# MLP Strassen up-projection: spreading the down-operand preparation over later blocks, and full-height low halves in the attention logits

A Trainium2 kernel in Tile, reviewed for correctness before it was run.

## The reference

~~~python
import math
import jax, jax.numpy as jnp
from jax import lax
import numpy as np
D_MODEL = 2048
BATCH = 1
SEQ = 512
DEPTH = 1
HEAD_DIM = 64
MIX_WIDTH = D_MODEL
SWA_WIDTH = 3 * MIX_WIDTH // 8
SWA_HEADS = SWA_WIDTH // HEAD_DIM
SWA_KV_HEADS = SWA_HEADS // 3
SWA_GROUP = SWA_HEADS // SWA_KV_HEADS
WINDOW = 128
SWA_BLOCK = 128
REL_BUCKETS = 32
REL_MAX_DIST = 128
GLA_WIDTH = 3 * MIX_WIDTH // 8
GLA_HEADS = 4
GLA_DV = GLA_WIDTH // GLA_HEADS
GLA_DK = GLA_DV // 2
GLA_LOWRANK = 16
GLA_CHUNK = 64
GATE_NORMALIZER = 16.0
GATE_LOG_MIN = -1.0
SB_WIDTH = MIX_WIDTH - SWA_WIDTH - GLA_WIDTH
SB_HEADS = SB_WIDTH // HEAD_DIM
SB_BLOCK = 128
D_FF = 4 * D_MODEL
RMS_EPS = 1e-6
NEG_INF = -1e30
PROJ_SIZES = (
    SWA_WIDTH, SWA_KV_HEADS * HEAD_DIM, SWA_KV_HEADS * HEAD_DIM,
    GLA_HEADS * GLA_DK, GLA_HEADS * GLA_DK, GLA_WIDTH, GLA_WIDTH, GLA_LOWRANK,
    SB_WIDTH, SB_WIDTH, SB_WIDTH,
)
PROJ_WIDTH = sum(PROJ_SIZES)
kernel_name = 'hybrid_swa_gla_stickbreak_block'
def rmsnorm(x, gain, eps=RMS_EPS):
    xf = x.astype(jnp.float32)
    y = xf * lax.rsqrt(jnp.mean(xf * xf, axis=-1, keepdims=True) + eps)
    return (y * gain.astype(jnp.float32)).astype(x.dtype)
def t5_causal_bucket(dist):
    max_exact = REL_BUCKETS // 2
    is_small = dist < max_exact
    ratio = jnp.log(jnp.maximum(dist, 1).astype(jnp.float32) / max_exact) / math.log(REL_MAX_DIST / max_exact)
    large = max_exact + (ratio * (REL_BUCKETS - max_exact)).astype(jnp.int32)
    large = jnp.minimum(large, REL_BUCKETS - 1)
    return jnp.where(is_small, dist, large)
def swa_sink_attention(q, k, v, sinks, rel_bias):
    B, S = q.shape[:2]
    nb = S // SWA_BLOCK
    qb = q.reshape(B, nb, SWA_BLOCK, SWA_KV_HEADS, SWA_GROUP, HEAD_DIM)
    kb = k.reshape(B, nb, SWA_BLOCK, SWA_KV_HEADS, HEAD_DIM)
    vb = v.reshape(B, nb, SWA_BLOCK, SWA_KV_HEADS, HEAD_DIM)
    pad = ((0, 0), (1, 0), (0, 0), (0, 0), (0, 0))
    kw = jnp.concatenate([jnp.pad(kb, pad)[:, :-1], kb], axis=2)
    vw = jnp.concatenate([jnp.pad(vb, pad)[:, :-1], vb], axis=2)
    logits = jnp.einsum('bnqhgd,bnkhd->bnhgqk', qb, kw).astype(jnp.float32) * (HEAD_DIM ** -0.5)
    qpos = jnp.arange(SWA_BLOCK) + SWA_BLOCK
    kpos = jnp.arange(2 * SWA_BLOCK)
    dist = qpos[:, None] - kpos[None, :]
    in_window = (dist >= 0) & (dist < WINDOW)
    key_abs = jnp.arange(nb)[:, None] * SWA_BLOCK - SWA_BLOCK + kpos[None, :]
    mask = in_window[None, :, :] & (key_abs >= 0)[:, None, :]
    bias = rel_bias.astype(jnp.float32)[t5_causal_bucket(jnp.maximum(dist, 0))]
    bias = bias.transpose(2, 0, 1).reshape(SWA_KV_HEADS, SWA_GROUP, SWA_BLOCK, 2 * SWA_BLOCK)
    logits = jnp.where(mask[None, :, None, None], logits + bias[None, None], NEG_INF)
    sink_col = jnp.broadcast_to(
        sinks.astype(jnp.float32).reshape(1, 1, SWA_KV_HEADS, SWA_GROUP, 1, 1),
        logits.shape[:-1] + (1,))
    probs = jax.nn.softmax(jnp.concatenate([logits, sink_col], axis=-1), axis=-1)[..., :-1]
    out = jnp.einsum('bnhgqk,bnkhd->bnqhgd', probs.astype(v.dtype), vw)
    return out.reshape(B, S, SWA_HEADS * HEAD_DIM)
def gla_chunked(q, k, v, log_gate):
    B, S, H, dk = q.shape
    dv = v.shape[-1]
    n = S // GLA_CHUNK
    f32 = jnp.float32
    q = (q.astype(f32) * dk ** -0.5).reshape(B, n, GLA_CHUNK, H, dk)
    k = k.astype(f32).reshape(B, n, GLA_CHUNK, H, dk)
    v = v.astype(f32).reshape(B, n, GLA_CHUNK, H, dv)
    b = jnp.cumsum(log_gate.reshape(B, n, GLA_CHUNK, H, dk), axis=2)
    b_last = b[:, :, -1:]
    q_dec = q * jnp.exp(b)
    k_inv = k * jnp.exp(-b)
    k_end = k * jnp.exp(b_last - b)
    causal = jnp.tril(jnp.ones((GLA_CHUNK, GLA_CHUNK), dtype=bool))
    scores = jnp.where(causal, jnp.einsum('bnthk,bnshk->bnhts', q_dec, k_inv), 0.0)
    o_intra = jnp.einsum('bnhts,bnshv->bnthv', scores, v)
    d_state = jnp.einsum('bnshk,bnshv->bnhkv', k_end, v)
    decay = jnp.exp(b_last[:, :, 0])
    def step(state, inp):
        dec, ds = inp
        return dec[..., None] * state + ds, state
    init = jnp.zeros((B, H, dk, dv), f32)
    _, s_prev = lax.scan(step, init, (decay.swapaxes(0, 1), d_state.swapaxes(0, 1)))
    s_prev = s_prev.swapaxes(0, 1)
    o_inter = jnp.einsum('bnthk,bnhkv->bnthv', q_dec, s_prev)
    return (o_intra + o_inter).reshape(B, S, H, dv)
def stick_breaking_attention(q, k, v):
    B, S, H, D = q.shape
    nb = S // SB_BLOCK
    qb = q.reshape(B, nb, SB_BLOCK, H, D).swapaxes(0, 1)
    kpos = jnp.arange(S)
    scale = D ** -0.5
    def block(args):
        q_blk, i = args
        z = jnp.einsum('bqhd,bshd->bhqs', q_blk, k).astype(jnp.float32) * scale
        qpos = i * SB_BLOCK + jnp.arange(SB_BLOCK)
        strict = kpos[None, :] < qpos[:, None]
        log_beta = jax.nn.log_sigmoid(z)
        log_1m_beta = jnp.where(strict, jax.nn.log_sigmoid(-z), 0.0)
        between = lax.cumsum(log_1m_beta, axis=3, reverse=True) - log_1m_beta
        w = jnp.where(strict, jnp.exp(log_beta + between), 0.0)
        return jnp.einsum('bhqs,bshd->bqhd', w.astype(v.dtype), v)
    out = lax.map(block, (qb, jnp.arange(nb)))
    return out.swapaxes(0, 1).reshape(B, S, H * D)
def token_mixing(h, w_in, sinks, rel_bias, gla_gate_w, gla_gate_b, gla_norm,
                 swa_out_norm, sb_out_norm, w_out):
    B, S, _ = h.shape
    proj = h @ w_in
    split_at = np.cumsum(PROJ_SIZES)[:-1].tolist()
    aq, ak, av, bq, bk, bv, br, blr, cq, ck, cv = jnp.split(proj, split_at, axis=-1)
    out_a = swa_sink_attention(
        aq.reshape(B, S, SWA_HEADS, HEAD_DIM),
        ak.reshape(B, S, SWA_KV_HEADS, HEAD_DIM),
        av.reshape(B, S, SWA_KV_HEADS, HEAD_DIM), sinks, rel_bias)
    out_a = rmsnorm(out_a, swa_out_norm)
    gate_pre = (blr @ gla_gate_w + gla_gate_b).astype(jnp.float32)
    log_gate = jnp.maximum(jax.nn.log_sigmoid(gate_pre) / GATE_NORMALIZER, GATE_LOG_MIN)
    o_b = gla_chunked(
        bq.reshape(B, S, GLA_HEADS, GLA_DK),
        bk.reshape(B, S, GLA_HEADS, GLA_DK),
        bv.reshape(B, S, GLA_HEADS, GLA_DV),
        log_gate.reshape(B, S, GLA_HEADS, GLA_DK))
    o_b = rmsnorm(o_b, gla_norm).reshape(B, S, GLA_WIDTH).astype(h.dtype)
    out_b = o_b * jax.nn.silu(br)
    out_c = stick_breaking_attention(
        cq.reshape(B, S, SB_HEADS, HEAD_DIM),
        ck.reshape(B, S, SB_HEADS, HEAD_DIM),
        cv.reshape(B, S, SB_HEADS, HEAD_DIM))
    out_c = rmsnorm(out_c, sb_out_norm)
    mixed = jnp.concatenate([out_a, out_b, out_c], axis=-1)
    return mixed @ w_out
def squared_relu_mlp(h, w1, w2):
    return jnp.square(jax.nn.relu(h @ w1)) @ w2
def setup_inputs(seed: int = 0) -> dict:
    key = jax.random.key(seed)
    ks = jax.random.split(key, 15)
    f32 = jnp.float32
    def nrm(k, shape, scale):
        return jax.random.normal(k, shape, f32) * scale
    def gain(k, shape):
        return 1.0 + 0.05 * jax.random.normal(k, shape, f32)
    return {
        'x': nrm(ks[0], (BATCH, SEQ, D_MODEL), 1.0),
        'norm_mix': gain(ks[1], (DEPTH, D_MODEL)),
        'w_in': nrm(ks[2], (DEPTH, D_MODEL, PROJ_WIDTH), D_MODEL ** -0.5),
        'swa_sinks': nrm(ks[3], (DEPTH, SWA_HEADS), 0.5),
        'rel_bias': nrm(ks[4], (REL_BUCKETS, SWA_HEADS), 0.5),
        'gla_gate_w': nrm(ks[5], (DEPTH, GLA_LOWRANK, GLA_HEADS * GLA_DK), GLA_LOWRANK ** -0.5),
        'gla_gate_b': nrm(ks[6], (DEPTH, GLA_HEADS * GLA_DK), 0.1),
        'gla_norm': gain(ks[7], (DEPTH, GLA_DV)),
        'swa_out_norm': gain(ks[8], (DEPTH, SWA_WIDTH)),
        'sb_out_norm': gain(ks[9], (DEPTH, SB_WIDTH)),
        'w_out': nrm(ks[10], (DEPTH, MIX_WIDTH, D_MODEL), MIX_WIDTH ** -0.5),
        'norm_mlp': gain(ks[11], (DEPTH, D_MODEL)),
        'w_mlp_in': nrm(ks[12], (DEPTH, D_MODEL, D_FF), D_MODEL ** -0.5),
        'w_mlp_out': nrm(ks[13], (DEPTH, D_FF, D_MODEL), D_FF ** -0.5),
        'norm_final': gain(ks[14], (D_MODEL,)),
    }
def reference(x, norm_mix, w_in, swa_sinks, rel_bias, gla_gate_w, gla_gate_b, gla_norm,
              swa_out_norm, sb_out_norm, w_out, norm_mlp, w_mlp_in, w_mlp_out, norm_final):
    for l in range(DEPTH):
        h = rmsnorm(x, norm_mix[l])
        x = x + token_mixing(h, w_in[l], swa_sinks[l], rel_bias, gla_gate_w[l], gla_gate_b[l],
                             gla_norm[l], swa_out_norm[l], sb_out_norm[l], w_out[l])
        h = rmsnorm(x, norm_mlp[l])
        x = x + squared_relu_mlp(h, w_mlp_in[l], w_mlp_out[l])
    return rmsnorm(x, norm_final)
_drawn_inputs = setup_inputs
def setup_inputs(seed=0):
    import zlib
    import numpy as np
    out = dict(_drawn_inputs(seed))
    spreads = {}
    factors = {'swa_sinks': 5.782,
     'gla_gate_b': 4.081,
     'gla_norm': 10.212,
     'sb_out_norm': 7.697,
     'swa_out_norm': 4.263,
     'norm_mlp': 2.99}
    for name, (base, spread) in spreads.items():
        noise = np.random.default_rng([zlib.crc32(name.encode()), seed]).standard_normal(out[name].shape)
        drawn = base * np.exp(spread * noise) if base else spread * noise
        out[name] = __import__('jax').numpy.asarray(drawn.astype(out[name].dtype))
    for name, factor in factors.items():
        out[name] = (out[name] * factor).astype(out[name].dtype)
    return out
~~~

## The kernel before

This version passed the check below.

Parts that the change does not touch are left out, as marked.

~~~python
import math
from contextlib import ExitStack, nullcontext
import numpy as np
import concourse.bass as bass
import concourse.tile as tile
from concourse import mybir
from concourse._compat import with_exitstack
F32 = mybir.dt.float32
F32R = mybir.dt.float32r
BF16 = mybir.dt.bfloat16
I32 = mybir.dt.int32
AF = mybir.ActivationFunctionType
ALU = mybir.AluOpType
AX = mybir.AxisListType
P = 128
SEQ = 512
NT = SEQ // P
DM = 2048
DFF = 8192
HD = 64
SWA_H = 12
SWA_KV = 4
GLA_H = 4
DK = 96
DV = 192
LR = 16
SB_H = 8
EPS = 1e-6
NEG = -1e30
O_AQ, O_AK, O_AV = 0, 768, 1024
O_BQ, O_BK, O_BV, O_BR, O_LR = 1280, 1664, 2048, 2816, 3584
O_CQ, O_CK, O_CV = 3600, 4112, 4624
# ... lines 33 to 54 left out
def trunk(ctx, tc, x, norm_mix, w_in, sinks, rel_bias, gate_w, gate_b, gla_norm,
          swa_norm, sb_norm, w_out, norm_mlp, w1, w2, norm_final, hconst, honehot, out):
    nc = tc.nc
    V, S, G, T = nc.vector, nc.scalar, nc.gpsimd, nc.tensor
    S.preload_act_table_set("natural_log_exp_and_others")
    cst = ctx.enter_context(tc.tile_pool(name="cst", bufs=1))
    wp = ctx.enter_context(tc.tile_pool(name="wp", bufs=2))
    tp4 = ctx.enter_context(tc.tile_pool(name="tp4", bufs=4))
    sm = ctx.enter_context(tc.tile_pool(name="sm", bufs=4))
    dp = ctx.enter_context(tc.tile_pool(name="dp", bufs=1, space=bass.MemoryType.DRAM))
    pg = ctx.enter_context(tc.tile_pool(name="pg", bufs=4, space=bass.MemoryType.PSUM))
    pz = ctx.enter_context(tc.tile_pool(name="pz", bufs=4, space=bass.MemoryType.PSUM))
    def bcast(src, n, parts=P):
        return src.rearrange("(o n) -> o n", o=1).broadcast_to([parts, n])
    ident = cst.tile([P, P], F32, name="ident")
    nc.sync.dma_start(ident, hconst[:, 0:P])
    mhalf = cst.tile([P, 4], F32, name="mhalf")
    V.memset(mhalf, -0.5)
    def rsqrt_mean(ss, n, width):
        v = sm.tile([P, n], F32, tag=f"v{n}", name="v")
        V.tensor_scalar(out=v, in0=ss, scalar1=1.0 / width, scalar2=EPS, op0=ALU.mult, op1=ALU.add)
        r = sm.tile([P, n], F32, tag=f"r{n}", name="r")
# ... lines 77 to 81 left out
    def weights(segs, first=True):
        parts = []
        with tc.high_priority() if first else nullcontext():
            raw = wp.tile([P, 4, 512], F32, tag="raw", name="raw", bufs=2)
# ... lines 86 to 90 left out
            for half in range(2):
                part = raw[:, 2 * half : 2 * half + 2]
                hi = wp.tile([P, 2, 512], F32R, tag="whi", name="whi", bufs=3)
                lo = wp.tile([P, 2, 512], F32R, tag="wlo", name="wlo", bufs=3)
# ... lines 95 to 97 left out
        return parts
    def products(ps, stat, mov, first, last):
        (sh, sl), (mh, ml) = stat, mov
        T.matmul(ps, lhsT=sh, rhs=mh, start=first, stop=False)
        T.matmul(ps, lhsT=sh, rhs=ml, start=False, stop=False)
        T.matmul(ps, lhsT=sl, rhs=mh, start=False, stop=last)
    def gemm_block(groups, acts, orient, evac, ahead=None):
        banks = []
        ng = len(groups)
        for gi, segs in enumerate(groups):
            wt = ahead(gi) if ahead else weights(segs)
            ah, al = acts[gi]
            for j in range(4):
                if gi == 0:
                    banks.append(pg.tile([P, 512], F32, tag="acc", name="acc"))
                js = slice(j * P, (j + 1) * P)
                for k in range(4):
                    wh, wl = wt[k // 2]
                    kk = k % 2
                    first = gi == 0 and k == 0
                    last = gi == ng - 1 and k == 3
                    if orient == "A":
                        products(banks[j], (ah[:, k, js], al[:, k, js]), (wh[:, kk], wl[:, kk]), first, last)
                    else:
                        products(banks[j], (wh[:, kk, js], wl[:, kk, js]), (ah[:, k], al[:, k]), first, last)
                if gi == ng - 1:
                    evac(j, banks[j])
    nbank = [4]
    def bank(name):
        if nbank[0] < 0:
            if name != "Y":
                return pg.tile([P, 512], F32, tag="acc", name=name)
            nbank[0] = 4
        ring = [(pg, "acc")] * 4 + [(pz, "z")] * 4
        pool, tag = ring[nbank[0] % 8]
        nbank[0] += 1
        return pool.tile([P, 512], F32, tag=tag, name=name)
    def add(out_, a, b, eng=G):
        eng.tensor_tensor(out=out_, in0=a, in1=b, op=ALU.add)
    def sub(out_, a, b, eng=G):
        eng.tensor_tensor(out=out_, in0=a, in1=b, op=ALU.subtract)
    ORDER = ("A11", "S1", "S2", "A12", "S3", "S4", "A22")
    ORDER0 = ("A11", "A12", "S1", "S2", "S4", "S3", "A22")
    def t_operands(quad, order, ahead=True, before=None):
        b11, b12, b21, b22 = ([quad(i, j, h) for h in range(2)] for i in (1, 2) for j in (1, 2))
        shape = [P, b11[0].shape[1], b11[0].shape[2]]
        def diff(o, a, b):
            for h in range(2):
                sub(o[h], a[h], b[h], V)
        src = {"A11": b11, "S1": b12, "S2": b12, "A12": b21, "S3": b11, "S4": b22, "A22": b21}
        for p in order:
            if before:
                before(p)
            with tc.high_priority() if ahead else nullcontext():
                res = []
                for half in src[p]:
                    hi = wp.tile(shape, F32R, tag="whi", name="whi", bufs=3)
                    lo = wp.tile(shape, F32R, tag="wlo", name="wlo", bufs=3)
                    S.activation(hi, half, AF.Copy)
                    V.tensor_tensor(out=lo, in0=half, in1=hi.bitcast(F32), op=ALU.subtract)
                    res.append((hi, lo))
                if p == "A11":
                    diff(b12, b12, b11)
                elif p == "S1":
                    diff(b12, b22, b12)
                elif p == "S2":
                    diff(b11, b12, b11)
                if p == max("S2", "A12", key=order.index):
                    diff(b21, b21, b12)
            yield p, res
    def raw_tiles(srcs, more):
        res = []
        with tc.high_priority():
            for i, ap in enumerate(srcs):
                raw = (wp, more)[i // 2].tile([P, 4, 512], F32, tag="raw", name="raw", bufs=2)
                nc.sync.dma_start(raw, ap.rearrange("(k p) n -> p k n", p=P))
                res.append(raw)
        return res
    def strassen(quad, sops, mm, nb, after, order=ORDER, before=None, by_rows=False, ahead=True):
        X = Y = Z = None
        for p, wt in t_operands(quad, order, ahead, before):
            if p == "A11":
                X = dst = [bank("X") for _ in range(nb)]
            elif p == "S1":
                Z = dst = [bank("Z") for _ in range(nb)]
            elif p == "A12":
                Y = dst = [bank("Y") for _ in range(nb)]
            else:
                dst = Z if p == "S4" else X
            starts = p in ("A11", "S1", "A12")
            for us in ((0,), (1,)) if by_rows and p == order[-1] else ((0, 1),):
                for h in range(2):
                    mm(dst, sops[p], wt[h], h, h == 0 and starts, us)
                after(p, X, Y, Z, us)
    ph1 = ExitStack()
    hp = ph1.enter_context(tc.tile_pool(name="hp", bufs=4, side="right"))
    pre = ExitStack()
    so = pre.enter_context(tc.tile_pool(name="so", bufs=1))
    px = ExitStack()
    xp = px.enter_context(tc.tile_pool(name="xp", bufs=1))
    def new_h(name):
        return (hp.tile([P, 4, 512], F32R, tag="hh", name=name + "h"),
                hp.tile([P, 4, 512], F32R, tag="hl", name=name + "l"))
    def t4k(name, shape):
        return tp4.tile(list(shape), F32, tag="t", name=name)
    def sa(name, shape=(P, 512), dt=F32):
        return ps.tile(list(shape), dt, tag="sa", name=name, bufs=6)
    def sb(name, shape=(P, 384), dt=F32):
        return p0.tile(list(shape), dt, tag="sb", name=name, bufs=6)
    def own(tag, bufs, name, shape=(P, 512), dt=F32):
        pool = ps if tag in ("raw2", "qkh", "v", "bias") else p0 if tag == "bqk" else pr if tag == "stage" else p1
        return pool.tile(list(shape), dt, tag=tag, name=name, bufs=bufs)
    def raw2(name):
        return own("raw2", 3, name)
    def qkh(name, shape=(P, 512), dt=F32):
        return own("qkh", 6, name, shape, dt)
    def stage(name):
        return own("stage", 3, name)
    def cv_stage(name):
        return so.tile([P, 512], F32, tag="cv", name=name, bufs=3)
    def values(name):
        return own("v", 2, name, (P, NT, HD))
    def junk():
        return tp4.tile([P, 512], BF16, tag="junk", name="junk", bufs=2)
    def kgroups(cols):
        return [[w_in[g * 512 : (g + 1) * 512, a:b] for a, b in cols] for g in range(4)]
    gT = cst.tile([P, 16], F32, name="gT")
    nc.sync.dma_start(gT, norm_mix)
    hT = [new_h(f"hT{q}") for q in range(4)]
    ssq = sm.tile([P, NT, 4], F32, tag="ssq", name="ssq")
    cv_groups = kgroups([(O_CV, O_CV + 512)])
    cv_weights = {}
    for q in range(4):
        xs = []
        for t in range(NT):
            xt = xp.tile([P, 512], F32, tag="xt", name="xt", bufs=16)
# ... lines 234 to 237 left out
        for a in range(4):
            tp = pz.tile([P, 512], F32, tag="z", name="tp")
# ... lines 240 to 247 left out
    ss4 = sm.tile([P, NT], F32, tag="ss4", name="ss4")
    V.reduce_sum(ss4, ssq, axis=AX.X)
    rt = cst.tile([P, NT], F32, name="rt")
    V.tensor_copy(rt, rsqrt_mean(ss4, NT, DM))
    R = cst.tile([P, SEQ], F32, name="R")
    ones = t4k("ones", (P, P))
    V.memset(ones, 1.0)
    def spread_rows():
        rp_ = pz.tile([P, 512], F32, tag="z", name="rps")
# ... lines 257 to 261 left out
    dmix = {k: dp.tile([SEQ, w], F32, name=f"dmix{k}") for k, w in ((1536, 512), (0, 512), (512, 256), (768, 256), (1024, 512))}
# ... lines 263 to 281 left out
    def ev_cols(dst):
# ... lines 283 to 286 left out
        return f
    def pipeline(items, stages, between=None):
        state = [dict() for _ in items]
        for step in range(len(items) + len(stages) - 1):
# ... lines 291 to 297 left out
    QS = HD ** -0.5
    dcv = dp.tile([SEQ, 512], F32, name="dcv")
    dcq, dck = ([dp.tile([P, SEQ], F32, name=f"{n}{j}") for j in range(4)] for n in ("dcq", "dck"))
    def cv_ahead(gi):
        return cv_weights[gi] if gi in cv_weights else weights(cv_groups[gi])
    def h_operands(g):
# ... lines 304 to 307 left out
        def whole(name):
            t = tp4.tile([P, 4, 256], F32, tag="t", name=name)
# ... lines 310 to 312 left out
        def parts(name, t):
            hi, lo = (so.tile([P, 4, 256], F32R, tag="s", name=n, bufs=8) for n in ("sh", "sl"))
# ... lines 315 to 330 left out
    bdram = dp.tile([SWA_H, P, 384], F32, name="bdram")
    def t5_bias():
        rb = so.tile([33, SWA_H], F32, name="rb")
        nc.sync.dma_start(rb[0:32], rel_bias)
        V.memset(rb[32:33], 1.0)
        oh = so.tile([33, 384], F32, name="oh")
        nc.sync.dma_start(oh, honehot)
        bps = pz.tile([P, 512], F32, tag="z", name="bps")
        T.matmul(bps[:SWA_H, :384], lhsT=rb, rhs=oh, start=True, stop=True)
        bv_sb = so.tile([SWA_H, 384], F32, name="bv_sb")
# ... lines 341 to 345 left out
    so2 = pre.enter_context(tc.tile_pool(name="so2", bufs=1, reuse_waits="tile"))
    hops.append(h_operands(1))
    cqk = [so2.tile([P, 4, 512], F32, name=f"cqk{n}") for n in range(2)]
    for g in range(2):
        sops = hops[g]
        raws = raw_tiles([w_in[k : k + 512, c : c + 512] for k in (g * 1024, g * 1024 + 512) for c in (O_CQ, O_CK)], so2)
        def quad(i, j, h):
            return raws[2 * (i - 1) + j - 1][:, 2 * h : 2 * h + 2]
        def mm(dst, s, wt, h, start, rows):
            (sh, sl, _), (wh, wl) = s, wt
            for u in rows:
                for j in range(2):
                    js = slice((2 * u + j) * P, (2 * u + j + 1) * P)
                    o = dst[u][:, j * 256 : (j + 1) * 256]
                    for k in range(2):
# ... lines 361 to 363 left out
                        T.matmul(o, lhsT=wl[:, k, js], rhs=sh[:, kc], start=False, stop=h == 1 and k == 1, skip_group_check=True)
        def after(p, X, Y, Z, rows):
            bk, th, nh, first = {"A11": (X, 0, 0, 1), "S1": (Z, 1, 1, 1), "S2": (X, 0, 1, 1), "A12": (Y, 0, 0, 0),
                                 "S3": (X, 1, 1, 0), "S4": (Z, 0, 1, 0), "A22": (X, 1, 0, 1)}[p]
# ... lines 368 to 374 left out
            if g and p in ("S4", "A22"):
                for u in rows:
                    for j in (2 * u, 2 * u + 1):
                        a = cqk[nh][:, j]
                        (V if p == "A22" else G).tensor_tensor(out=a, in0=a, in1=R, op=ALU.mult)
                        nc.sync.dma_start((dcq, dck)[nh][j], a)
        strassen(quad, sops, mm, 2, after, (ORDER0, ORDER)[g], by_rows=g == 1)
        if g == 0:
            spread_rows()
            t5_bias()
    pre.close()
    p0 = ph1.enter_context(tc.tile_pool(name="p0", bufs=1, reuse_waits="tile"))
    ps = ph1.enter_context(tc.tile_pool(name="ps", bufs=1, reuse_waits="tile"))
    pr = ph1.enter_context(tc.tile_pool(name="pr", bufs=1, reuse_waits="tile"))
    p1 = ph1.enter_context(tc.tile_pool(name="p1", bufs=1, reuse_waits="tile"))
    con = p1.tile([P, 2 * P + 2], F32, name="con")
# ... lines 391 to 396 left out
    identb = p0.tile([P, P], BF16, name="identb")
    negb = p0.tile([P, P], BF16, name="negb")
    V.tensor_copy(identb, ident)
    V.tensor_copy(negb, negf)
    sinkb = ps.tile([P, SWA_H], F32, name="sinkb")
    nc.sync.dma_start(sinkb, bcast(sinks, SWA_H))
    ggla = p1.tile([P, DV], F32, name="ggla")
    nc.sync.dma_start(ggla, bcast(gla_norm, DV))
    gw2 = p1.tile([33, 384], F32, name="gw2")
# ... lines 406 to 408 left out
    def twice(src):
        raw = raw2("raw2")
        for u in range(2):
            nc.sync.dma_start(raw[u * HD : (u + 1) * HD], src)
        return raw
    def split_q(raw):
        qh = qkh("qh", dt=F32R)
        S.activation(qh, raw, AF.Copy, scale=QS)
        hi = slice(HD, P)
        V.scalar_tensor_tensor(out=qh[hi], in0=raw[hi], scalar=QS, in1=qh[hi].bitcast(F32),
                               op0=ALU.mult, op1=ALU.subtract)
        return qh
    def split_k(raw):
        kh = qkh("kh", dt=F32R)
        kl = qkh("kl", (HD, 512), F32R)
        S.activation(kh, raw, AF.Copy)
        V.tensor_tensor(out=kl, in0=raw[:HD], in1=kh[:HD].bitcast(F32), op=ALU.subtract)
        return kh, kl
    def qk(z, qh, qs, k, ks, last=True):
        kh, kl = k
        T.matmul(z, lhsT=qh[:, qs], rhs=kh[:, ks], start=True, stop=False, skip_group_check=True)
        T.matmul(z, lhsT=qh[:HD, qs], rhs=kl[:, ks], start=False, stop=last, skip_group_check=True)
    hd, oC = {}, {}
    oc = [t4k("oc", (P, 2, 512)) for _ in range(2)]
    def sb_load(st, h, i):
        if i == 0:
            rows = slice(h % 2 * HD, h % 2 * HD + HD)
            v = values("cv")
            hd[h] = [twice(dcq[h // 2][rows]), twice(dck[h // 2][rows]), v]
            nc.sync.dma_start(v, dcv[:, h * HD : (h + 1) * HD].rearrange("(j p) d -> p j d", p=P))
    def sb_split(st, h, i):
        if i == 0:
            q, k, v = hd[h]
            hd[h] = split_q(q), split_k(k), v
    def sb_logits(st, h, i):
        n = (i + 1) * P
        m = max(n, 256)
        z = st["z"] = pz.tile([P, 512], F32, tag="z", name="z")
        qh, k, _ = hd[h]
        qk(z[:, :m], qh, slice(i * P, n), k, slice(0, m), False)
        T.matmul(z[:, i * P : n], lhsT=identb, rhs=negb, start=False, stop=True, skip_group_check=True)
        e = st["e"] = sa("e")
        S.activation(e[:, :n], z[:, :n], AF.Abs)
        S.activation(e[:, :n], e[:, :n], AF.Exp, scale=-1.0)
        S.activation(e[:, :n], e[:, :n], AF.Ln, bias=1.0)
    def sb_weights(st, h, i):
        n = (i + 1) * P
        z, e = st["z"], st["e"]
        V.scalar_tensor_tensor(out=e[:, :n], in0=z[:, :n], scalar=0.0, in1=e[:, :n], op0=ALU.max, op1=ALU.add)
        c = st["c"] = sa("c")
        rev = slice(n - 1, None, -1)
        V.tensor_tensor_scan(out=c[:, rev], data0=e[:, rev], data1=e[:, rev],
                             initial=0.0, op0=ALU.add, op1=ALU.bypass)
        V.tensor_tensor(out=c[:, :n], in0=z[:, :n], in1=c[:, :n], op=ALU.subtract)
        S.activation(c[:, :n], c[:, :n], AF.Exp)
    def sb_transpose(st, h, i):
        n = (i + 1) * P
        tp = pz.tile([P, 512], F32, tag="z", name="wtp")
# ... lines 467 to 470 left out
    def sb_values(st, h, i):
        u = h % 2
        if i == 0 and u == 0:
            oC[h // 2] = pz.tile([P, 512], F32, tag="z", name="oC")
# ... lines 475 to 488 left out
    ss = sm.tile([P, NT], F32, tag="ss4", name="ss4")
# ... lines 490 to 496 left out
    dsil = [dp.tile([P, 768], F32, name=f"dsil{t}") for t in range(NT)]
    dav = dp.tile([SEQ, 256], F32, name="dav")
# ... lines 499 to 524 left out
    lps = pz.tile([P, 512], F32, tag="z", name="lps")
# ... lines 526 to 529 left out
    blr = p0.tile([33, 512], F32, tag="blr", name="blr")
    V.memset(blr[32:33], 1.0)
    V.tensor_tensor(out=blr[0:32], in0=lps[0:32], in1=R[0:32], op=ALU.mult)
    dbc = [[dp.tile([P, 512], F32, name=f"dbc{i}{t}") for t in range(NT)] for i in range(3)]
# ... lines 534 to 550 left out
    def gl_gates(st, t):
        ts = slice(t * P, (t + 1) * P)
        zp = pz.tile([P, 512], F32, tag="z", name="gate")
# ... lines 554 to 560 left out
        bp = pz.tile([P, 512], F32, tag="z", name="bcum")
# ... lines 562 to 567 left out
        lp = pz.tile([P, 512], F32, tag="z", name="blater")
# ... lines 569 to 572 left out
        dec = st["dec"] = sm.tile([P, 8], F32, tag="dec", name="dec")
        S.activation(dec[:DK], lp[:DK, 384:392], AF.Exp)
        G.tensor_tensor(out=ke, in0=st["bk"], in1=ke, op=ALU.mult)
    def gl_scores(st, t):
        if t:
            load_v(st, t)
        for nm in ("qd", "ki"):
            tp = pz.tile([P, 512], F32, tag="z", name="gtp")
# ... lines 581 to 584 left out
        sp = pz.tile([P, 512], F32, tag="z", name="sp")
# ... lines 586 to 593 left out
    def gl_values(st, t):
# ... lines 595 to 598 left out
        for c in range(2):
# ... lines 600 to 604 left out
            new = tp4.tile([DK, 768], F32, tag="t1", name="st", bufs=2)
            for pr, vt in enumerate(st["bv"]):
                dsp = pz.tile([P, 512], F32, tag="z", name="dsp")
# ... lines 608 to 621 left out
        ssb = sm.tile([P, GLA_H], F32, tag="ssb", name="ssb")
        ob = []
        os = [pz.tile([P, 512], F32, tag="z", name="oB") for _ in range(2)]
# ... lines 625 to 663 left out
    daqk = [[dp.tile([P, SEQ], F32, name=f"daqk{half}{j}") for j in range(4)] for half in range(2)]
    def aqk_block(half):
        gemm_block(kgroups([(O_AK + 128 * half, O_AK + 128 * half + 128), (O_AQ + 384 * half, O_AQ + 384 * half + 384)]),
                   hT, "W", ev_cols(daqk[half]))
# ... lines 668 to 690 left out
    def sw_logits(st, h, ip):
        if h % 2 == 0 and ip == 0:
            sw[h // 2] = [sm.tile([P, NT, 2], F32, tag=n, name=n, bufs=3) for n in ("mx", "nm", "den")]
        mx, nm, den = sw[h // 2]
        qh, bias = qb[h]
        z = pz.tile([P, 512], F32, tag="z", name="z")
        L = st["L"] = sa("L")
# ... lines 698 to 717 left out
    def sw_transpose(st, h, ip):
        tp = pz.tile([P, 512], F32, tag="z", name="ptp")
# ... lines 720 to 729 left out
    def sw_values(st, h, ip):
        hu, hq = h % 2, h // 2
        if hu == 0 and ip == 0:
            oA[hq] = pz.tile([P, 512], F32, tag="z", name="oA")
        o = oA[hq]
        v = kv[h // 3][1]
        for u in range(2):
            i = 2 * ip + u
            c = i * P + hu * HD
            for j in range(2 if i else 1):
                s = u * 256 + j * P
                T.matmul(o[:, c : c + HD], lhsT=st["pT"][:, s : s + P], rhs=v[:, max(i - 1, 0) + j],
                         start=(hu == 0 and i == 0 and j == 0), stop=(hu == 1 and i == NT - 1 and j == 1),
                         skip_group_check=True)
        if hu == 0 or ip == 0:
            return
        mx, nm, den = sw[hq]
        es = sm.tile([P, NT, 2], F32, tag="es", name="es")
        pair = sinkb[:, h - 1 : h + 1].rearrange("p (o a) -> p o a", o=1).broadcast_to([P, NT, 2])
        V.tensor_tensor(out=es, in0=pair, in1=mx, op=ALU.subtract)
        S.activation(es, es, AF.Exp)
        V.tensor_tensor(out=es, in0=es, in1=den, op=ALU.add)
        V.reciprocal(es, es)
        for i in range(NT):
            V.tensor_tensor(out=oa[i][:, hq * P : (hq + 1) * P].rearrange("p (a d) -> p a d", a=2),
                            in0=o[:, i * P : (i + 1) * P].rearrange("p (a d) -> p a d", a=2),
                            in1=es[:, i].rearrange("p (a o) -> p a o", o=1).broadcast_to([P, 2, HD]), op=ALU.mult)
    pipeline([(h, ip) for h in range(SWA_H) for ip in range(2)],
             [sw_load, sw_split, sw_logits, sw_probs, sw_transpose, sw_values],
             {12: lambda: aqk_block(1)})
    gswa = [sa("gswa", (P, 384)) for _ in range(2)]
    for c in range(2):
        nc.sync.dma_start(gswa[c], bcast(swa_norm[c * 384 : (c + 1) * 384], 384))
    ss = sm.tile([P, NT, 2], F32, tag="ss8", name="ss8")
# ... lines 764 to 766 left out
    ssr = sm.tile([P, NT], F32, tag="ss4", name="ss4")
# ... lines 768 to 776 left out
    s1 = ctx.enter_context(tc.tile_pool(name="s1", bufs=16, side="right", reuse_waits="tile"))
    s3 = ctx.enter_context(tc.tile_pool(name="s3", bufs=4, side="right", reuse_waits="tile"))
    s4 = ctx.enter_context(tc.tile_pool(name="s4", bufs=1, side="right", reuse_waits="tile"))
    s2 = ctx.enter_context(tc.tile_pool(name="s2", bufs=9, side="right", reuse_waits="tile"))
    rp = ctx.enter_context(tc.tile_pool(name="rp", bufs=2, reuse_waits="tile"))
    def slot(pool, name, shape, dt=F32):
        return pool.tile(list(shape), dt, tag="s", name=name)
    nbank[0] = -1
    def row_group(acc, sops, wsrc, k1, k2, done=None, order=ORDER, rscale=None, before=None):
        for np_ in range(2):
            raws = raw_tiles([wsrc[k : k + 512, n * 1024 + np_ * 512 : n * 1024 + np_ * 512 + 512]
                              for k in (k1, k2) for n in range(2)], rp)
            def quad(i, j, h):
                return raws[2 * (i - 1) + j - 1][:, 2 * h : 2 * h + 2]
            def mm(dst, s, wt, h, start, rows):
                (sh, sl, _), (wh, wl) = s, wt
                for u in rows:
                    us = slice(u * P, (u + 1) * P)
                    for k in range(2):
                        kc = 2 * h + k
                        T.matmul(dst[u], lhsT=sh[:, kc, us], rhs=wh[:, k], start=start and k == 0, stop=False, skip_group_check=True)
                        T.matmul(dst[u], lhsT=sh[:, kc, us], rhs=wl[:, k], start=False, stop=False, skip_group_check=True)
                        T.matmul(dst[u], lhsT=sl[:, kc, us], rhs=wh[:, k], start=False, stop=h == 1 and k == 1, skip_group_check=True)
            def after(p, X, Y, Z, rows):
                todo = {"A11": (X, 0, 0), "S1": (Z, 1, 1), "S2": (X, 0, 1), "A12": (Y, 0, 0),
                        "S3": (X, 1, 1), "S4": (Z, 0, 1), "A22": (X, 1, 0)}[p]
                bk, th, nh = todo
                for u in rows:
                    a = acc[2 * th + u][nh][:, np_ * 512 : np_ * 512 + 512]
                    if rscale:
                        V.scalar_tensor_tensor(out=a, in0=bk[u], scalar=rscale[2 * th + u], in1=a, op0=ALU.mult, op1=ALU.add)
                    else:
                        V.tensor_tensor(out=a, in0=bk[u], in1=a, op=ALU.add)
                if done:
                    done(p, np_, rows)
            strassen(quad, sops, mm, 2, after, order, None if np_ else before, by_rows=done and np_)
    places = [(s1, s1, True)] * 7 + [(s1, s2, True)] + [(s2, s2, True)] * 3
    def new_op():
        pool = places.pop(0)
        return slot(pool[0], "sh", (P, 4, 256), F32R), slot(pool[1], "sl", (P, 4, 256), F32R), pool
    def will_free(*names_ops):
        places.extend(op[2] for op in names_ops)
    def split_bank(ps, hi, lo):
        S.activation(hi, ps, AF.Copy)
        V.tensor_tensor(out=lo, in0=ps, in1=hi.bitcast(F32), op=ALU.subtract)
    def nat_transpose(nat, op, u):
        ps = bank("tp")
# ... lines 824 to 827 left out
    def load_acc(src):
        rows = []
        acc_pool = {(0, 0): s4, (1, 0): s1, (2, 0): s2, (3, 0): s2}
        for t in range(NT):
            rows.append([slot(acc_pool.get((t, nh), s3), "acc", (P, 1024)) for nh in range(2)])
            for nh in range(2):
                nc.sync.dma_start(rows[t][nh], src(t, nh))
        return rows
    def s_operands(a, put, spare, eng, order=ORDER):
        def each(f, o, x, y):
            for u, tiles in enumerate(zip(o, x, y)):
                f(*tiles, eng[u % len(eng)])
        t = []
        for p in order:
            if p == "S1":
                each(sub, a[1, 1], a[1, 1], a[2, 1])
                each(add, a[2, 1], a[2, 1], a[2, 2])
            elif p == "S2":
                t.extend(spare())
                each(sub, t, a[2, 2], a[1, 1])
            elif p == "S4":
                each(sub, a[1, 2], a[1, 2], t)
            put(p, {"A11": a[1, 1], "S1": a[2, 1], "S2": t, "A12": a[1, 2], "S3": a[1, 1],
                    "S4": a[1, 2], "A22": a[2, 2]}[p])
            yield p
    QUADS = ((1, 1), (2, 1), (2, 2), (1, 2))
    def mixed_operands(k1, k2, tile_=lambda n: tp4.tile([P, 2, 512], F32, tag="t", name=n), spare=None):
        a, sops = {}, {}
        for i, j in QUADS:
            n = tile_("nat")
# ... lines 858 to 884 left out
    dx2 = [[dp.tile([P, 1024], F32, name=f"dx2{t}{nh}") for nh in range(2)] for t in range(NT)]
    gm = cst.tile([P, 16], F32, name="gm")
    nc.sync.dma_start(gm, norm_mlp)
    up_ops = {}
    xsq = [sm.tile([P, 4], F32, tag="ssq4", name="xsq") for _ in range(NT)]
    AT = {"A11": (0, 0), "A12": (0, 1), "A21": (1, 0), "A22": (1, 1)}
# ... lines 891 to 911 left out
    def temp(name, h, pool):
        if pool is None:
            part[name, h] = tp4.tile([P, 4, 256], F32, tag="t", name=name)
# ... lines 915 to 943 left out
    ENG = ((V, V), (V, V))
    STEPS = {
# ... lines 946 to 953 left out
    BEFORE = {
# ... lines 955 to 959 left out
    def row_rms2(sq, t):
        ss = sm.tile([P, 1], F32, tag="ss", name="ss")
        V.reduce_sum(ss, sq[t], axis=AX.X)
        v = cst.tile([P, 1], F32, name=f"r2{t}")
# ... lines 964 to 966 left out
    def row_scale(sq, t):
        ss = sm.tile([P, 1], F32, tag="ss", name="ss")
        V.reduce_sum(ss, sq[t], axis=AX.X)
        return rsqrt_mean(ss, 1, DM)
    FINAL = {"A12": (0, 0), "S3": (1, 1), "S4": (0, 1), "A22": (1, 0)}
    def squares(sq, t, nh, np_):
        junk = tp4.tile([P, 512], BF16, tag="junk", name="junk", bufs=2)
        S.activation(junk, acc[t][nh][:, np_ * 512 : np_ * 512 + 512], AF.Square,
                     accum_out=sq[t][:, 2 * np_ + nh : 2 * np_ + nh + 1])
    def x2_done(p, np_, rows):
        if (np_, p) in STEPS and rows[-1] == 1:
            STEPS[np_, p]()
        if p not in FINAL:
            return
        th, nh = FINAL[p]
        cs = slice(np_ * 512, np_ * 512 + 512)
        for u in rows:
            t = 2 * th + u
            nc.sync.dma_start(dx2[t][nh][:, cs], acc[t][nh][:, cs])
            squares(xsq, t, nh, np_)
    row_group(acc, sops, w_out, 0, 512, x2_done, ORDER0)
    def up_operand(p):
        if p in BEFORE:
            BEFORE[p]()
    NG = DFF // 1024
    dS = [{p: [dp.tile([P, 4, 256], F32, name=f"dS{g}{p}{n}") for n in range(2)] for p in ORDER} for g in range(NG)]
    quads = {}
    def down_quads(b):
        g, j = divmod(b, 2)
        if j == 0:
            quads.clear()
        for i in (1, 2):
            if j == 0 or g == NG - 1:
                a = tp4.tile([P, 4, 256], F32, tag="t", name="av")
            else:
                a = slot((s1, s4)[i - 1], "av", (P, 4, 256))
            quads[i, j + 1] = a
    def down_split(g, p, t, last=False):
        hi = tp4.tile([P, 4, 256], F32R, tag="t1", name="dh", bufs=2)
        lo = t.bitcast(F32R) if last else tp4.tile([P, 4, 256], F32R, tag="t1", name="dl", bufs=2)
        S.activation(hi, t, AF.Copy)
        V.tensor_tensor(out=lo, in0=t, in1=hi.bitcast(F32), op=ALU.subtract)
        nc.sync.dma_start(dS[g][p][0], hi.bitcast(F32))
        nc.sync.dma_start(dS[g][p][1], lo.bitcast(F32))
    def down_half(b, th):
        g, j = divmod(b, 2)
        a = quads
        if (j, th) == (0, 0):
            down_split(g, "A11", a[1, 1])
        elif (j, th) == (0, 1):
            sub(a[1, 1], a[1, 1], a[2, 1], V)
            down_split(g, "S3", a[1, 1])
        elif (j, th) == (1, 0):
            down_split(g, "A12", a[1, 2])
        else:
            down_split(g, "A22", a[2, 2])
            add(a[2, 1], a[2, 1], a[2, 2], V)
            down_split(g, "S1", a[2, 1], True)
            sub(a[1, 1], a[2, 2], a[1, 1], V)
            down_split(g, "S2", a[1, 1])
            sub(a[1, 2], a[1, 2], a[1, 1], V)
            down_split(g, "S4", a[1, 2], True)
    for b in range(DFF // 512):
        raws = raw_tiles([w1[k * 512 : (k + 1) * 512, b * 512 : (b + 1) * 512] for k in range(4)], rp)
        def wquad(i, j, h):
            return raws[2 * (i - 1) + h][:, :, (j - 1) * 256 : j * 256]
        def mm(dst, s, wt, h, start, rows):
            (sh, sl, _), (wh, wl) = s[h], wt
            for j in range(2):
                js = slice(j * P, (j + 1) * P)
                o = dst[0][:, j * 256 : (j + 1) * 256]
                for k in range(4):
                    T.matmul(o, lhsT=wh[:, k, js], rhs=sh[:, k], start=start and j == 0 and k == 0, stop=False, skip_group_check=True)
                    T.matmul(o, lhsT=wh[:, k, js], rhs=sl[:, k], start=False, stop=False, skip_group_check=True)
                    T.matmul(o, lhsT=wl[:, k, js], rhs=sh[:, k], start=False, stop=h == 1 and k == 3, skip_group_check=True)
        down_quads(b)
        done = []
        def view(th, nh):
            return quads[th + 1, b % 2 + 1][:, 2 * nh : 2 * nh + 2]
        def finish(th, nh):
            v = view(th, nh)
            S.activation(v, v, AF.Square)
            if th in done:
                down_half(b, th)
            done.append(th)
        def after(p, X, Y, Z, rows):
            bk = {"S1": Z, "S4": Z, "A12": Y}.get(p, X)[0].rearrange("p (j q) -> p j q", j=2)
            th, nh, first = {"A11": (0, 0, 1), "S1": (1, 1, 1), "S2": (0, 1, 1), "A12": (0, 0, 0),
                             "S3": (1, 1, 0), "S4": (0, 1, 0), "A22": (1, 0, 1)}[p]
            v = view(th, nh)
            if p == "A22":
                S.activation(v, bk, AF.Relu)
            elif first:
                S.copy(v, bk)
            else:
                V.tensor_tensor(out=v, in0=bk, in1=v, op=ALU.add)
                S.activation(v, v, AF.Relu)
            if not first or p == "A22":
                finish(th, nh)
        strassen(wquad, up_ops, mm, 1, after, *((ORDER0, up_operand) if b == 0 else ()), ahead=b > 0)
    fsq = [sm.tile([P, 4], F32, tag="ssq4", name="fsq") for _ in range(NT)]
    gfin = []
    def finish_rows(t):
        r = row_scale(fsq, t)
        for nh, np_ in ((0, 0), (1, 0), (1, 1), (0, 1)):
            cs = slice(np_ * 512, np_ * 512 + 512)
            a = acc[t][nh][:, cs]
            if t >= 2 and nh == 0 and np_:
                V.scalar_tensor_tensor(out=a, in0=a, scalar=r, in1=gfin[nh][:, cs], op0=ALU.mult, op1=ALU.mult)
            elif nh == 1 and np_ == 0:
                V.tensor_scalar_mul(a, a, r)
            else:
                S.activation(a, a, AF.Copy, scale=r)
            c0 = nh * 1024 + np_ * 512
            nc.sync.dma_start(out[t * P : (t + 1) * P, c0 : c0 + 512], a)
    def y_done(p, np_, rows):
        if p not in FINAL:
            return
        th, nh = FINAL[p]
        cs = slice(np_ * 512, np_ * 512 + 512)
        for u in rows:
            t = 2 * th + u
            squares(fsq, t, nh, np_)
            if np_ and p == "A22":
                finish_rows(t)
            else:
                a = acc[t][nh][:, cs]
                (V if np_ and th else G).tensor_tensor(out=a, in0=a, in1=gfin[nh][:, cs], op=ALU.mult)
        if np_ and p == "S3":
            finish_rows(0)
            finish_rows(1)
    places = [op[2] for p in ORDER for op in up_ops[p] if op[2][2]]
    r2 = [row_rms2(xsq, t) for t in range(NT)]
    def down_operands(g):
        sops = {}
        for p in ORDER:
            op = sops[p] = new_op()
            for n in range(2):
                nc.sync.dma_start(op[n].bitcast(F32), dS[g][p][n])
        will_free(*(sops[p] for p in ORDER))
        return sops
    for g in range(NG):
        sops = down_operands(g)
        if g == 0:
            acc = load_acc(lambda t, nh: dx2[t][nh])
        if g == NG - 1:
            pool = places.pop(0)
            for nh in range(2):
                gt = slot(pool[nh], "gfin", (P, 1024))
                nc.sync.dma_start(gt, bcast(norm_final[nh * 1024 : (nh + 1) * 1024], 1024))
                gfin.append(gt)
        row_group(acc, sops, w2, g * 1024, g * 1024 + 512, *((y_done, ORDER0) if g == NG - 1 else (None, ORDER)), rscale=r2)
_INS = ['x', 'norm_mix', 'w_in', 'swa_sinks', 'rel_bias', 'gla_gate_w', 'gla_gate_b', 'gla_norm',
        'swa_out_norm', 'sb_out_norm', 'w_out', 'norm_mlp', 'w_mlp_in', 'w_mlp_out', 'norm_final']
def kernel(**inputs):
    import concourse.bacc as _bacc
    from concourse.bass_utils import run_bass_kernel_spmd as _run
    nc = _bacc.Bacc("TRN2", target_bir_lowering=False, num_devices=1)
    arrays, args = {}, []
    def add(name, a):
        arrays[name] = a
        args.append(nc.dram_tensor(name, a.shape, mybir.dt.from_np(a.dtype), kind="ExternalInput").ap())
    for name in _INS:
# ... lines 1130 to 1132 left out
        if name in ("norm_mix", "norm_mlp"):
            a = a.reshape(16, P).T
        add(f"in_{name}", np.ascontiguousarray(a))
    c, oh = host_constants()
    add("const_masks", c)
    add("const_buckets", oh)
    args.append(nc.dram_tensor("out", (SEQ, DM), F32, kind="ExternalOutput").ap())
    with tile.TileContext(nc, schedule_with_timeline_sim=True) as tc:
        trunk(tc, *args)
    r = _run(nc, [arrays], core_ids=[0])
    return np.asarray(r.results[0]["out"]).reshape(1, SEQ, DM)
~~~

## The change

Most of the operand sums and hi/lo splits for the down projection used to run in a burst at the end of every second up-projection block. They are now queued in `steps` and released one at a time from `strassen` through a `beside` hook. `tc.issue_after` places each one behind the weight split of its step on ScalarE and VectorE, so the weight splits that feed TensorE come first. Separately, `split_k` now forms the low part of the keys on all 128 partitions, so the second logits matmul contracts over the full height and also adds the low-by-low term.

~~~diff
--- before.py
+++ after.py
@@ -137,8 +137,9 @@
     def sub(out_, a, b, eng=G):
         eng.tensor_tensor(out=out_, in0=a, in1=b, op=ALU.subtract)
     ORDER = ("A11", "S1", "S2", "A12", "S3", "S4", "A22")
     ORDER0 = ("A11", "A12", "S1", "S2", "S4", "S3", "A22")
+    split = [None, None]
     def t_operands(quad, order, ahead=True, before=None):
         b11, b12, b21, b22 = ([quad(i, j, h) for h in range(2)] for i in (1, 2) for j in (1, 2))
         shape = [P, b11[0].shape[1], b11[0].shape[2]]
         def diff(o, a, b):
@@ -152,10 +153,10 @@
                 res = []
                 for half in src[p]:
                     hi = wp.tile(shape, F32R, tag="whi", name="whi", bufs=3)
                     lo = wp.tile(shape, F32R, tag="wlo", name="wlo", bufs=3)
-                    S.activation(hi, half, AF.Copy)
-                    V.tensor_tensor(out=lo, in0=half, in1=hi.bitcast(F32), op=ALU.subtract)
+                    split[:] = (S.activation(hi, half, AF.Copy).ins,
+                                V.tensor_tensor(out=lo, in0=half, in1=hi.bitcast(F32), op=ALU.subtract).ins)
                     res.append((hi, lo))
                 if p == "A11":
                     diff(b12, b12, b11)
                 elif p == "S1":
@@ -172,11 +173,14 @@
                 raw = (wp, more)[i // 2].tile([P, 4, 512], F32, tag="raw", name="raw", bufs=2)
                 nc.sync.dma_start(raw, ap.rearrange("(k p) n -> p k n", p=P))
                 res.append(raw)
         return res
-    def strassen(quad, sops, mm, nb, after, order=ORDER, before=None, by_rows=False, ahead=True):
+    def strassen(quad, sops, mm, nb, after, order=ORDER, before=None, by_rows=False, ahead=True, beside=None):
         X = Y = Z = None
         for p, wt in t_operands(quad, order, ahead, before):
+            if beside:
+                with tc.issue_after(split[0]), tc.issue_after(split[1]):
+                    beside(order.index(p))
             if p == "A11":
                 X = dst = [bank("X") for _ in range(nb)]
             elif p == "S1":
                 Z = dst = [bank("Z") for _ in range(nb)]
@@ -419,16 +423,16 @@
                                op0=ALU.mult, op1=ALU.subtract)
         return qh
     def split_k(raw):
         kh = qkh("kh", dt=F32R)
-        kl = qkh("kl", (HD, 512), F32R)
+        kl = qkh("kl", dt=F32R)
         S.activation(kh, raw, AF.Copy)
-        V.tensor_tensor(out=kl, in0=raw[:HD], in1=kh[:HD].bitcast(F32), op=ALU.subtract)
+        V.tensor_tensor(out=kl, in0=raw, in1=kh.bitcast(F32), op=ALU.subtract)
         return kh, kl
     def qk(z, qh, qs, k, ks, last=True):
         kh, kl = k
         T.matmul(z, lhsT=qh[:, qs], rhs=kh[:, ks], start=True, stop=False, skip_group_check=True)
-        T.matmul(z, lhsT=qh[:HD, qs], rhs=kl[:, ks], start=False, stop=last, skip_group_check=True)
+        T.matmul(z, lhsT=qh[:, qs], rhs=kl[:, ks], start=False, stop=last, skip_group_check=True)
     hd, oC = {}, {}
     oc = [t4k("oc", (P, 2, 512)) for _ in range(2)]
     def sb_load(st, h, i):
         if i == 0:
@@ -781,9 +785,9 @@
     rp = ctx.enter_context(tc.tile_pool(name="rp", bufs=2, reuse_waits="tile"))
     def slot(pool, name, shape, dt=F32):
         return pool.tile(list(shape), dt, tag="s", name=name)
     nbank[0] = -1
-    def row_group(acc, sops, wsrc, k1, k2, done=None, order=ORDER, rscale=None, before=None):
+    def row_group(acc, sops, wsrc, k1, k2, done=None, order=ORDER, rscale=None, before=None, beside=None):
         for np_ in range(2):
             raws = raw_tiles([wsrc[k : k + 512, n * 1024 + np_ * 512 : n * 1024 + np_ * 512 + 512]
                               for k in (k1, k2) for n in range(2)], rp)
             def quad(i, j, h):
@@ -808,9 +812,9 @@
                     else:
                         V.tensor_tensor(out=a, in0=bk[u], in1=a, op=ALU.add)
                 if done:
                     done(p, np_, rows)
-            strassen(quad, sops, mm, 2, after, order, None if np_ else before, by_rows=done and np_)
+            strassen(quad, sops, mm, 2, after, order, None if np_ else before, by_rows=done and np_, beside=beside)
     places = [(s1, s1, True)] * 7 + [(s1, s2, True)] + [(s2, s2, True)] * 3
     def new_op():
         pool = places.pop(0)
         return slot(pool[0], "sh", (P, 4, 256), F32R), slot(pool[1], "sl", (P, 4, 256), F32R), pool
@@ -1007,26 +1011,40 @@
         S.activation(hi, t, AF.Copy)
         V.tensor_tensor(out=lo, in0=t, in1=hi.bitcast(F32), op=ALU.subtract)
         nc.sync.dma_start(dS[g][p][0], hi.bitcast(F32))
         nc.sync.dma_start(dS[g][p][1], lo.bitcast(F32))
+    steps = {}
     def down_half(b, th):
         g, j = divmod(b, 2)
-        a = quads
+        q = dict(quads)
+        def at(block, i, f):
+            steps.setdefault((block, i), []).append(f)
+        def s3():
+            sub(q[1, 1], q[1, 1], q[2, 1], V)
+            down_split(g, "S3", q[1, 1])
+        def s12():
+            add(q[2, 1], q[2, 1], q[2, 2], V)
+            sub(q[1, 1], q[2, 2], q[1, 1], V)
+        def s4():
+            sub(q[1, 2], q[1, 2], q[1, 1], V)
+            down_split(g, "S4", q[1, 2], True)
         if (j, th) == (0, 0):
-            down_split(g, "A11", a[1, 1])
+            down_split(g, "A11", q[1, 1])
         elif (j, th) == (0, 1):
-            sub(a[1, 1], a[1, 1], a[2, 1], V)
-            down_split(g, "S3", a[1, 1])
+            at(b + 1, 4, s3)
         elif (j, th) == (1, 0):
-            down_split(g, "A12", a[1, 2])
+            down_split(g, "A12", q[1, 2])
         else:
-            down_split(g, "A22", a[2, 2])
-            add(a[2, 1], a[2, 1], a[2, 2], V)
-            down_split(g, "S1", a[2, 1], True)
-            sub(a[1, 1], a[2, 2], a[1, 1], V)
-            down_split(g, "S2", a[1, 1])
-            sub(a[1, 2], a[1, 2], a[1, 1], V)
-            down_split(g, "S4", a[1, 2], True)
+            at(b + 1, 3, lambda: down_split(g, "A22", q[2, 2]))
+            at(b + 1, 4, s12)
+            at(b + 1, 5, s4)
+            at(b + 2, 5, lambda: down_split(g, "S1", q[2, 1], True))
+            at(b + 2, 6, lambda: down_split(g, "S2", q[1, 1]))
+    def steps_of(block):
+        def beside(i):
+            for f in steps.pop((block, i), ()):
+                f()
+        return beside
     for b in range(DFF // 512):
         raws = raw_tiles([w1[k * 512 : (k + 1) * 512, b * 512 : (b + 1) * 512] for k in range(4)], rp)
         def wquad(i, j, h):
             return raws[2 * (i - 1) + h][:, :, (j - 1) * 256 : j * 256]
@@ -1062,9 +1080,9 @@
                 V.tensor_tensor(out=v, in0=bk, in1=v, op=ALU.add)
                 S.activation(v, v, AF.Relu)
             if not first or p == "A22":
                 finish(th, nh)
-        strassen(wquad, up_ops, mm, 1, after, *((ORDER0, up_operand) if b == 0 else ()), ahead=b > 0)
+        strassen(wquad, up_ops, mm, 1, after, *((ORDER0, up_operand) if b == 0 else ()), ahead=b > 0, beside=steps_of(b))
     fsq = [sm.tile([P, 4], F32, tag="ssq4", name="fsq") for _ in range(NT)]
     gfin = []
     def finish_rows(t):
         r = row_scale(fsq, t)
@@ -1114,9 +1132,11 @@
             for nh in range(2):
                 gt = slot(pool[nh], "gfin", (P, 1024))
                 nc.sync.dma_start(gt, bcast(norm_final[nh * 1024 : (nh + 1) * 1024], 1024))
                 gfin.append(gt)
-        row_group(acc, sops, w2, g * 1024, g * 1024 + 512, *((y_done, ORDER0) if g == NG - 1 else (None, ORDER)), rscale=r2)
+        beside = steps_of(2 * NG + g)
+        row_group(acc, sops, w2, g * 1024, g * 1024 + 512,
+                  *((y_done, ORDER0) if g == NG - 1 else (None, ORDER)), rscale=r2, beside=beside)
 _INS = ['x', 'norm_mix', 'w_in', 'swa_sinks', 'rel_bias', 'gla_gate_w', 'gla_gate_b', 'gla_norm',
         'swa_out_norm', 'sb_out_norm', 'w_out', 'norm_mlp', 'w_mlp_in', 'w_mlp_out', 'norm_final']
 def kernel(**inputs):
     import concourse.bacc as _bacc
~~~

## The check

The check is the build for the chip, then a run in the instruction-level simulator with its race detector on. The run must end, and the outputs must be finite and agree with the reference within bounds. The ways it can end:

A. it passes
B. a data race: two accesses to the same memory (SBUF, PSUM or DRAM) that nothing orders, a PSUM bank conflict among them
C. a semaphore race: a wait that different increments can meet, or an increment or clear that is not ordered with a wait and can change what the wait sees
D. deadlock or hang: instructions wait on each other for ever, whether the build finds the cycle, the simulator stops, or the run times out
E. NaN or inf turns up in an output or on the way
F. wrong values: finite, but they differ from the reference by more than the check allows
G. a read of memory that was never written or still holds another tile's data, or an access out of bounds
H. the build refuses the kernel: no space, an operand or instruction that the hardware rules do not allow, or a check of the builder such as low-precision accumulation
I. the chip stops the program with an error

## The review, before the run

**Attention split.** `twice` fills both halves of `raw`, and `kh` was already split over 128 partitions. `qh` holds the high part in rows 0–63 and the remainder in rows 64–127. With a full `kl`, the second matmul gives high·kl + low·kl, so the sum is (qh+ql)(kh+kl), which is slightly more accurate. The `qkh` slot keeps its 2 KiB per partition. Safe.

**Algebra of the deferred steps.** S3 overwrites `q[1,1]` with a11−a21. `s12` then makes a21+a22 and a22−(a11−a21), and `s4` makes a12−S2. The A22 split at step 3 precedes these. `q = dict(quads)` keeps the tiles across `quads.clear()`, and the closures bind their own `g`. Safe.

**Steps left after the loop.** Block 15 queues work for blocks 16 and 17, which `steps_of(2 * NG + g)` runs in down groups 0 and 1. `steps.pop` stops the second `np_` pass from repeating them. `dS[7]` is read only at g = 7. Safe.

**s1, s4 and t1 slots.** `q[1,2]` and `q[2,2]` of group g finish at steps 5 and 4 of block 2g+2. Their successors are first written in block 2g+3. The `t1` tiles need only their split and DMA. Safe.

**tp4 tag "t", 4 slots: the place that deserves the least trust.** `q[1,1]` and `q[2,1]` of a group now live until `at(b + 2, 6, ...)` and `at(b + 2, 5, ...)`, which are steps 6 and 5 of block 2g+3. For ordinary groups this is 2 + 2 tiles. Group g+2 first writes in block 2g+4, after both are done.

The last group differs. `if j == 0 or g == NG - 1` puts all four of its tiles in this tag:
- Group 6: two tiles from block 12, held to block 15, steps 5 (S1) and 6 (S2).
- Group 7, block 14: two tiles, held into blocks 16 and 17.
- Group 7, block 15: two more, first written at steps 0 and 1.

That is six live tiles for four slots. The old code finished group 6 within block 13, so four were enough.

Whether reordering can rescue it depends on the edges:
1. Block 15's A11 evacuation, `S.copy(v, bk)`, writes `quads[1, 2]` and needs a slot. The earliest one comes from group 6's S1 split.
2. That split is traced under `tc.issue_after(split[0]), tc.issue_after(split[1])`. It must therefore follow the weight split of block 15's step 5 on both engines.
3. `whi` and `wlo` have `bufs=3`, and each step takes two of each. Step 5's second half is the twelfth tile, so the ninth must be released, and that is S3's first half. S3's matmuls must have run.
4. S3 accumulates into the same bank X as A11 and S2. S2's matmul cannot write X until the A11 copy has read it.
5. That copy is the one waiting in item 1.

The cycle is closed: A11 copy → slot → group 6 S1 split → block 15 S4 weight split → S3 matmul → S2 matmul → A11 copy. High priority on the weight splits does not help, because they run out of `whi` slots around step 3. Without the `issue_after` edges, the S1 split could be scheduled early and free a slot. With them, nothing can move. The scheduler should report this at build time.

**Races.** Tile still generates the semaphores. `issue_after` only adds same-engine ordering and removes no data dependency.

**API.** `.ins` is taken from concrete ScalarE and VectorE builders, and one edge is set per engine. A builder refusal is only a small risk.

Chances: A 5%, B 1%, C 0.5%, D 90%, E 0.5%, F 1%, G 0.5%, H 1%, I 0.5%.

Forecast: D

## The result

The version deadlocked.

~~~text
DeadlockException: Deadlock detected!
Tile raw_14460 (needed by I-14461, InstDMACopy from kernel.py::174) is waiting for a slot of tag 'raw' (without tag= or offset=, a tile's tag is its name) of pool 'rp' (bufs=2); all of that tag's slots are held by raw_13941, raw_13943.
Tile av_13945 (needed by I-14006, InstTensorCopy from kernel.py::1078) is waiting for a slot of tag 't' of pool 'tp4' (bufs=4); all of that tag's slots are held by av_12600, av_12601, av_13498, av_13499.
Tile acc_14448 (needed by I-14450, InstDMACopy from kernel.py::838) is waiting for a slot of tag 's' of pool 's2' (bufs=9); all of that tag's slots are held by sh_14420, sh_7468, sh_7537, sh_7541, sl_14421, sl_6745, sl_7469, sl_7538, sl_7542.
Tile acc_14449 (needed by I-14451, InstDMACopy from kernel.py::838) is waiting for a slot of tag 's' of pool 's3' (bufs=4); all of that tag's slots are held by acc_14441, acc_14445, sh_7463, sl_7464.
Tile sl_14433 (needed by I-14435, InstDMACopy from kernel.py::1123) is waiting for a slot of tag 's' of pool 's1' (bufs=16); all of that tag's slots are held by sh_14412, sh_14416, sh_14424, sh_14428, sh_14432, sh_6744, sh_7016, sh_7392, sh_7397, sl_14413, sl_14417, sl_14425, sl_14429, sl_7017, sl_7393, sl_7398.
Tile whi_14192 (needed by I-14194, InstActivation from kernel.py::157) is waiting for a slot of tag 'whi' (without tag= or offset=, a tile's tag is its name) of pool 'wp' (bufs=3); all of that tag's slots are held by whi_14067, whi_14071, whi_14188.
Tile raw_14458 (needed by I-14459, InstDMACopy from kernel.py::174) is waiting for a slot of tag 'raw' (without tag= or offset=, a tile's tag is its name) of pool 'wp' (bufs=2); all of that tag's slots are held by raw_13939, raw_14456.
If the tiles on a line above must be live at the same time, raise bufs= for their tag or give some of them another tag.
  line 1160, in kernel: with tile.TileContext(nc, schedule_with_timeline_sim=True) as tc:
~~~

## The repair

A later version passed the same check. Against the failing version:

~~~diff
--- before.py
+++ after.py
@@ -1031,20 +1031,21 @@
             down_split(g, "A11", q[1, 1])
         elif (j, th) == (0, 1):
             at(b + 1, 4, s3)
         elif (j, th) == (1, 0):
             down_split(g, "A12", q[1, 2])
         else:
             at(b + 1, 3, lambda: down_split(g, "A22", q[2, 2]))
             at(b + 1, 4, s12)
             at(b + 1, 5, s4)
-            at(b + 2, 5, lambda: down_split(g, "S1", q[2, 1], True))
-            at(b + 2, 6, lambda: down_split(g, "S2", q[1, 1]))
+            then = b + 1 if g == NG - 2 else b + 2
+            at(then, 5, lambda: down_split(g, "S1", q[2, 1], True))
+            at(then, 6, lambda: down_split(g, "S2", q[1, 1]))
     def steps_of(block):
         def beside(i):
             for f in steps.pop((block, i), ()):
                 f()
         return beside
     for b in range(DFF // 512):
         raws = raw_tiles([w1[k * 512 : (k + 1) * 512, b * 512 : (b + 1) * 512] for k in range(4)], rp)
         def wquad(i, j, h):
             return raws[2 * (i - 1) + h][:, :, (j - 1) * 256 : j * 256]
~~~

## Why

**The fault.** The lines at fault are the two that defer the last splits:

`at(b + 2, 5, lambda: down_split(g, "S1", q[2, 1], True))`
`at(b + 2, 6, lambda: down_split(g, "S2", q[1, 1]))`

They meet `if j == 0 or g == NG - 1`, which puts all four tiles of group 7 in tag `t` of `tp4`, which has four slots.

**Who holds.** Numbers go one per tile and one per instruction.
- `raw_13939`, `raw_13941` and `raw_13943` precede `av_13945`, and the next raws come after the down operands and `acc` tiles. So `av_13945` is `quads[1, 2]` of block 15.
- Counting back, block 14 takes 447 numbers (`av_13498`), block 13 takes 451 and block 12 takes 447 (`av_12600`).
- The holders are therefore group 6's two tiles from block 12 and group 7's two from block 14.

With block 15's two tiles, six are wanted and there are four slots.

**Code order.** The waiter is I-14006, the A11 evacuation `S.copy(v, bk)` in step 0 of block 15. The number checks out: two quad tiles, eight for the weight split, two diffs, one bank, 48 matmuls, then the copy. Group 6's two holders were first written earlier, in block 12. Their last readers are traced later than the waiter, in steps 5 and 6 of block 15. The slot is thus asked for before the code reaches its release, and only reordering could help.

**Why reordering could not help.** The S1 split is traced under `with tc.issue_after(split[0]), tc.issue_after(split[1]):`, so it must follow block 15's S4 weight split. That split is traced after S3's.
- I-14194 counts out as the second half of S3's split, and it lacks a `whi` slot.
- The holders `whi_14067` and `whi_14071` are S2's two halves. `whi_14188` is S3's first half.
- S2's matmuls accumulate into bank X, which the A11 copy must read first.

The ring is: A11 copy waits for a `t` slot; the slot waits for group 6's S1 split; that waits for the S4 weight split; that waits for `whi` slots; those wait for S2's matmuls; those wait for the A11 copy.

The other waits follow from block 15 not finishing. Three of its four raws stay held, and the down operands and `acc` loads wait for slots that the up operands still hold.

**The repair.** `then = b + 1 if g == NG - 2 else b + 2` moves only group 6's S1 and S2 splits to steps 5 and 6 of block 14. Their last reads then precede block 15's first write in code order, and four tiles are live in block 15. The data order holds: `s12` runs at step 4, and `s4` is queued ahead of S1 at step 5. This cures the overcommitment and silences nothing; the later version passed. Other groups may keep `b + 2`. For groups 0 to 5, block 2g+4 is the next to take `t` slots after block 2g+2, and group g's splits finish in block 2g+3. After group 7's tiles the printed code takes no further `t` slot.

The `split_k` and `qk` edits have nothing to do with it and stay in the repaired version.

**Not settled.** The message prints slot waits only, not the `issue_after` edges or the X-bank dependency. Those links are read from the code. They fit the fact that no `dh` tile appears as waiting for a `t1` slot. Whether the version would build without `issue_after`, or with `bufs=6` for tag `t`, is not run.

## On a chip

Nothing would reach a chip, because the scheduler raised `DeadlockException` while the `TileContext` was closing and no program came out. This rests on the tool message; nothing shown says what a chip would do.

## The review in hindsight

The forecast was right, and the step that decided it was the count for the last group: "That is six live tiles for four slots." The review then asked whether reordering could rescue it, and closed the ring through `issue_after`, the `whi` slots and bank X.

One link was argued loosely. "Step 5's second half is the twelfth tile, so the ninth must be released" assumes that slots come free in tile order. The tool shows the stop two tiles earlier, at the tenth, S3's second half. The holders are the fifth, sixth and ninth, while A12's seventh and eighth were already free. A12 writes bank Y, so its matmuls do not depend on the A11 copy and could pass S2's.

For the same reason "around step 3" should read step 4. Tracing which bank each product writes would have shown it: `dst` is Y for A12 and X for S2 and S3. The conclusion does not change: S2's two slots stay held either way, and S3's first half, which also waits on bank X, holds the third.

## What to carry to other kernels

When work is deferred to a later loop trip, recount the live tiles of each tag over the new lifetimes, and do the last trips separately wherever the allocation branches on the trip number. Where a slot's release now stands later in the code than the write that needs the slot, only reordering can save it. Then follow every ordering edge put on the releasing instruction, and see whether it leads back through another slot or a PSUM bank to the waiter.
